# A change to a kernel

A Trainium2 kernel in Tile. Each change is traced through the code before it is run; then its result is given, and at the end why.

## The inputs

From the reference program:

~~~python
D_MODEL = 1024
BATCH = 1
SEQ = 1024
DEPTH = 1
DEC_BATCH = 8
DEC_SEQ = 8
PAST_LEN = 8192
PAGE_SIZE = 128
D_FF = 2816
POOL_WINDOWS = (2, 4, 8, 16)
N_POOL_GROUPS = 4
POOL_WIDTH = D_MODEL
POOL_GROUP = POOL_WIDTH // N_POOL_GROUPS
POOL_HIST = 16 - 1
SSD_EXPAND = 2
D_INNER = SSD_EXPAND * D_MODEL
SSD_HEAD_DIM = 64
N_SSD_HEADS = D_INNER // SSD_HEAD_DIM
N_SSD_GROUPS = 4
HEADS_PER_GROUP = N_SSD_HEADS // N_SSD_GROUPS
D_STATE = 128
CONV_WIDTH = 4
BC_DIM = N_SSD_GROUPS * D_STATE
CONV_DIM = D_INNER + 2 * BC_DIM
CHUNK = 128
N_BRANCHES = 2
IN_PROJ_DIM = POOL_WIDTH + D_INNER + CONV_DIM + N_SSD_HEADS + N_BRANCHES * D_MODEL
EPS = 1e-6
kernel_name = 'hybrid_pool_ssd_macaron_step'
~~~

The reference program's inputs, by name, type and shape:

~~~text
x_prompt: float32 [1, 1024, 1024]
x_sample: float32 [8, 8, 1024]
state_pool: float32 [1, 8, 15, 1024]
state_conv: float32 [1, 8, 3, 3072]
state_ssm: float32 [1, 8, 32, 64, 128]
norm_ffn1: float32 [1, 1024]
ffn1_w_in: float32 [1, 1024, 5632]
ffn1_w_out: float32 [1, 2816, 1024]
norm_mix: float32 [1, 1024]
w_in: float32 [1, 1024, 8224]
pool_w_group: float32 [1, 4, 256, 256]
pool_scale: float32 [1, 1024]
pool_w_out: float32 [1, 1024, 1024]
conv_w: float32 [1, 4, 3072]
conv_b: float32 [1, 3072]
dt_bias: float32 [1, 32]
a_log: float32 [1, 32]
d_skip: float32 [1, 32]
ssd_norm: float32 [1, 2048]
ssd_w_out: float32 [1, 2048, 1024]
w_o: float32 [1, 1024, 1024]
norm_ffn2: float32 [1, 1024]
ffn2_w_in: float32 [1, 1024, 5632]
ffn2_w_out: float32 [1, 2816, 1024]
norm_final: float32 [1024]
~~~

## The kernel

This version passes the check below. Parts that the changes do not touch are left out, as marked.

~~~python
from contextlib import ExitStack
import concourse.bass as bass
import concourse.tile as tile
from concourse import mybir
from concourse.masks import make_identity
from concourse._compat import with_exitstack
F32 = mybir.dt.float32
F32R = mybir.dt.float32r
I32 = mybir.dt.int32
AF = mybir.ActivationFunctionType
ALU = mybir.AluOpType
P = 128
D = 1024
KD = D // P
# ... lines 15 to 17 left out
NB, NT = 8, 8
NS = NB * NT
EPS = 1e-6
HIST = 15
CH = 128
NH, NG, HPG, HD, DS = 32, 4, 8, 64, 128
# ... lines 24 to 26 left out
HALVES = (0, 1)
NTOK = (512, 576)
PIECES = (((0, 512),), ((0, 288), (288, 576)), ((0, 256),), ((256, 576),))
HALF_OF = (0, 1, 1, 1)
NPAIR = (256, 288)
N_ACT, N_PAIR, N_BIG, N_PD = 42, 8, 3, 4
N_RAW, N_W = 6, 3
N_FX, N_S, N_PDF = 17, 4, 6
N_PLAIN, N_APART = (3, 2), 1
# ... lines 36 to 44 stand in the diff
R_WAIT = 0.5
F_Y = 0.5
X1_AT = 4.0
T_AT, T_PACE = 2.0, 1.5
TURN_AT, CONST_AT = 60.0, 40.0
# ... lines 50 to 62 left out
):
    nc = tc.nc
    V, S, T, G = nc.vector, nc.scalar, nc.tensor, nc.gpsimd
    dma = nc.sync.dma_start
    cp = ctx.enter_context(tc.tile_pool(name="const", bufs=1))
    sp = ctx.enter_context(tc.tile_pool(name="work", bufs=2))
    dp = ctx.enter_context(tc.tile_pool(name="dram", bufs=1, space=bass.MemoryType.DRAM))
# ... lines 70 to 73 left out
    def act(shape=(P, 576), dt=F32, name="a"):
        return sp.tile(list(shape), dt, tag="act", bufs=N_ACT, name=nm(name))
# ... lines 76 to 79 left out
    def open_stage(name, npd):
        st = ExitStack()
        stage["p"] = st.enter_context(tc.tile_pool(name=name, bufs=2))
        stage["ps"] = st.enter_context(tc.tile_pool(name=name + "_psum", bufs=8, space=bass.MemoryType.PSUM))
# ... lines 84 to 87 left out
    def small(shape, name="s", bufs=2, dt=F32, pool=None):
        return (pool or stage["p"]).tile(list(shape), dt, tag=name, bufs=bufs, name=nm(name))
    def fx(dt=F32, name="x"):
        if stage["name"] == "mix":
            return act((P, 576), dt, name)
        return stage["p"].tile([P, 592], dt, tag="fx", bufs=N_FX, name=nm(name))
# ... lines 94 to 98 left out
    class Chain:
        def __init__(self, gen, delay):
            self.gen, self.due, self.done = gen, pe[0] + delay, False
        def step(self):
            try:
                self.due = pe[0] + (next(self.gen) or 0.0)
# ... lines 105 to 107 left out
    def start(gen, delay=0.0):
        c = Chain(gen, delay)
# ... lines 110 to 120 left out
    def finish(c):
        while not c.done:
            c.step()
    def tick():
        while chains:
# ... lines 126 to 135 left out
    def const(shape, src, name):
        t = cp.tile(list(shape), F32, tag=name, name=name)
# ... lines 138 to 142 left out
    G.memset(ones, 1.0)
    mhalf = cp.tile([P, 8], F32, tag="mhalf", name="mhalf")
    G.memset(mhalf, -0.5)
# ... lines 146 to 174 left out
    tri_s = cp.tile([NS, NS], F32, tag="tri_s", name="tri_s")
    strict_s = cp.tile([NS, NS], F32, tag="strict_s", name="strict_s")
    bsel = cp.tile([NS, NB], F32, tag="bsel", name="bsel")
    bsel3 = cp.tile([96, 4], F32, tag="bsel3", name="bsel3")
    invcnt = cp.tile([P, 16], F32, tag="invcnt", name="invcnt")
    dtb = cp.tile([NH, 1], F32, tag="dtb", name="dtb")
    Abc = cp.tile([P, NH], F32, tag="Abc", name="Abc")
# ... lines 182 to 184 left out
    def load_consts():
        yield from load_cols(nr0, nr1)
        yield from load_cols(nr1, nr)
        for t, src in ((tri, c_tri), (strict, c_strict), (tri_s, c_tri_s), (strict_s, c_strict_s), (bsel, c_bsel),
                       (invcnt, c_invcnt.partition_broadcast(P)), (dtb, dt_bias[0].rearrange("(h o) -> h o", o=1)),
                       (Abc, a_log[0].partition_broadcast(P))):
            hold(t, late[1][:1, 0, :1])
            dma(t, src)
        dsk = d_skip[0].rearrange("(q h) -> h q", h=2)
        for hh in range(2):
            hold(Dcol[hh * HD :], late[1][hh * HD : hh * HD + 1, 0, :1])
            dma(Dcol[hh * HD : (hh + 1) * HD, :], dsk[hh].partition_broadcast(HD))
        for i in range(3):
            hold(bsel3[i * 32 :], late[1][i * 32 : i * 32 + 1, 0, :1])
            dma(bsel3[i * 32 : (i + 1) * 32, :], c_bsel[0:32, 0:4])
        yield 12
        S.activation(Abc, Abc, AF.Exp)
# ... lines 202 to 208 stand in the diff
    def spill(name, n):
        return [[dp.tile([P, NTOK[h]], F32, tag=f"{name}{h}_{k}", name=f"{name}{h}_{k}") for k in range(n)] for h in HALVES]
    convd, zd, gd, dhd, dld = (spill(*a) for a in (("cv", 24), ("zd", 16), ("gd", 16), ("dh", KD), ("dl", KD)))
    xnd = [dp.tile([P, NTOK[0]], F32, tag=f"xn{k}", name=f"xnd{k}") for k in range(KD)]
    dtp = [dp.tile([P, 576], F32, tag=f"dtp{h}", name=f"dtp{h}") for h in HALVES]
    ahead = {}
    def hold(t, src):
        G.tensor_copy(t[:1, :1], src)
    def load_w(w, k0, nk, c0, ncol=P, behind=None, keep=False):
# ... lines 218 to 231 left out
        raw, wh, wl = (sp.tile([P, 4 * P], d, tag=t, bufs=n, name=nm(t))[:, : nk * ncol]
                       for t, d, n in (("wraw", F32, N_RAW), ("wh", F32R, N_W), ("wl", F32R, N_W)))
        if behind is not None:
            hold(raw, behind)
        dma(raw.rearrange("p (k c) -> p k c", c=ncol),
            w[k0 * P : (k0 + nk) * P, c0 : c0 + ncol].rearrange("(k p) c -> p k c", p=P))
        with tc.high_priority(hp[0]):
            S.activation(wh, raw, AF.Copy)
            V.tensor_tensor(wl, raw, wh.bitcast(F32), op=ALU.subtract)
        if keep:
            to = [dp.tile([P, nk * P], F32, tag=nm("part"), name=nm("part")) for _ in range(2)]
# ... lines 243 to 247 left out
    def part(w, chunks, wait=PART_W, pace=PART_PACE):
        for k0, nk, c0 in chunks:
            t = fx(name="pr")[:, : nk * P]
            dma(t.rearrange("p (k c) -> p k c", c=P),
                w[k0 * P : (k0 + nk) * P, c0 : c0 + P].rearrange("(k p) c -> p k c", p=P))
            yield wait
            a = fx(F32R, "ph")[:, : nk * P]
            split(t, a, t.bitcast(F32R))
            to = [dp.tile([P, nk * P], F32, tag=nm("part"), name=nm("part")) for _ in range(2)]
# ... lines 257 to 259 left out
            yield pace
    def products(out, Wh, Wl, kk, cs, xs, k, nk):
        for ps_, (W, lo_) in enumerate(((Wh, False), (Wh, True), (Wl, False))):
            for (h, fh, fl), pts in zip(xs, out):
                X = (fl if lo_ else fh)[k]
                for pt, (a, b) in zip(pts, PIECES[h]):
                    mm(pt[:, : b - a], W[:, kk, cs], X[:, a:b],
                       start=(k == 0 and ps_ == 0), stop=(k == nk - 1 and ps_ == 2))
    def banks(xs, tag, name):
        return [[psum(tag, name) for _ in PIECES[x[0]]] for x in xs]
    def dense(w, rk0, nk, c0, xs, tag="pd", name="pd", keep=False):
        out = banks(xs, tag, name)
        for kb in range(0, nk, 4):
            n4 = min(4, nk - kb)
            wh, wl = load_w(w, rk0 + kb, n4, c0, keep=keep and xs[0][0] == 0)
            for kk in range(n4):
                products(out, wh, wl, kk, slice(0, P), xs, kb + kk, nk)
                tick()
        return out
    def dense2(w, rk0, c0, xs, tags=("pd", "pd"), name="pd"):
        wh, wl = load_w(w, rk0, 2, c0, 2 * P)
        for j in range(2):
            out = banks(xs, tags[j], name)
            for k in range(2):
                products(out, wh, wl, k, slice(j * P, (j + 1) * P), xs, k, 2)
            yield out
            tick()
    def split(src, hi, lo, scale=1.0):
        S.activation(hi, src, AF.Identity, scale=scale)
        if isinstance(scale, float) and scale == 1.0:
            V.tensor_tensor(lo, src, hi.bitcast(F32), op=ALU.subtract)
        else:
            V.scalar_tensor_tensor(lo, src, scale, hi.bitcast(F32), op0=ALU.mult, op1=ALU.subtract)
    def rsqrt(r, ss):
# ... lines 294 to 300 stand in the diff
        for i, x in enumerate(tiles):
            if i == 0:
                S.activation(s, x, AF.Square)
            else:
                q = act((P, N), name="sq")
                S.activation(q, x, AF.Square)
# ... lines 307 to 313 stand in the diff
            mm(pt[:n, c : c + 1], s[:, c * P : c * P + n], ones[:, 0:1])
        sm = small((P, 3, 5), "rsm", 2, pool=sp)
        v = sm[:, 2, :nch]
        if h == 1:
            G.memset(sm[:, 2, 4:5], 1.0)
        V.tensor_scalar(sm[:, 2, :4], pt[:, :4], 1.0 / count, EPS, op0=ALU.mult, op1=ALU.add)
        if h == 1:
            V.tensor_scalar(sm[:NS, 2, 4:5], pt[:NS, 4:5], 1.0 / count, EPS, op0=ALU.mult, op1=ALU.add)
        rsqrt(sm[:, 0, :nch], v)
        yield R_WAIT0
        r = act((P, N), name="r")
        pr = psum("ps", "prb")
        for c in range(4):
            along(pr[:, c * P : (c + 1) * P], sm[:, 0], c)
        S.copy(r[:, :512], pr)
        if h == 1:
            along(pt[:, 64:128], sm[:, 0], 4, NS)
            S.copy(r[:, 512:], pt[:, 64:128])
        yield R_WAIT
        out.append(r)
        yield 1.5
# ... lines 335 to 337 left out
    def func(out, pts, h, f, scale=1.0):
        for pt, (a, b) in zip(pts, PIECES[h]):
            S.activation(out[:, a:b], pt[:, : b - a], f, scale=scale)
    def wino_weights(w, ka, kb, nk, ca, cb, raws=None):
# ... lines 342 to 344 left out
        def add(a, b, op, name):
            t = stage["p"].tile([P, 4 * P], F32, tag="wsum", bufs=N_S, name=nm(name))[:, : nk * P]
            with tc.high_priority(hp[0]):
                G.tensor_tensor(t, a, b, op=op)
# ... lines 349 to 366 left out
    def wino_raw(w, ka, kb, nk, ca, cb):
        out = []
        for k0, c0 in ((ka, ca), (kb, ca), (ka, cb), (kb, cb)):
            raw = sp.tile([P, 4 * P], F32, tag="wraw", bufs=N_RAW, name=nm("wraw"))[:, : nk * P]
            dma(raw.rearrange("p (k c) -> p k c", c=P), w[k0 * P : (k0 + nk) * P, c0 : c0 + P].rearrange("(k p) c -> p k c", p=P))
            out.append(raw)
        return out
    def wino(weights, nk, xs, after):
        banks = [[None] * 3 for _ in xs]
        for (p, b), (wh, wl) in zip(PRODUCTS, weights):
            for i, (h, X) in enumerate(xs):
                n = NPAIR[h]
                new = banks[i][b] is None
                if new:
                    banks[i][b] = psum("pd", "pw" + p)
                out = banks[i][b][:, :n]
                if h == 0:
                    both = banks[i][b].rearrange("p (a b) -> p a b", a=2)
                    for k in range(nk):
                        x = X[p][k]
                        mm(both, wh[:, k, :], x, start=new and k == 0, stop=False, free=True)
# ... lines 388 to 391 left out
                for k in range(nk):
                    xh, xl = X[p][k]
                    for j, (W, x) in enumerate(((wh, xh), (wh, xl), (wl, xh))):
                        mm(out, W[:, k, :], x, start=new and k == 0 and j == 0, stop=k == nk - 1 and j == 2, free=True)
                after(p, i, banks[i])
                tick()
    def combine(h, xn, hi, lo, hl, X, pace):
# ... lines 399 to 404 left out
        def sub(out, a, b):
            G.tensor_tensor(out, a, b, op=ALU.subtract)
# ... lines 407 to 415 left out
        for i in range(4):
            a, b = xn[i], xn[4 + i]
            sub(a[:, s_], a[:, s_], a[:, f])
            t2 = fx(name="t2")[:, f]
# ... lines 420 to 422 left out
            yield pace
# ... lines 424 to 426 left out
            yield pace
        yield None
        for i in range(4):
# ... lines 430 to 432 left out
            yield pace
    def ffn_in(wi, ff, xs):
# ... lines 435 to 481 left out
                V.tensor_tensor(g1, B, o["t1"], op=ALU.add)
# ... lines 483 to 511 left out
    def operands(prep, plain):
        X, behind = [{}, {}], []
        for h in HALVES:
            finish(prep[h][0])
            x = prep[h][1][0]
            gen = combine(h, x[3], x[1], x[2], x[4], X[h], T_PACE)
# ... lines 518 to 528 left out
    def ffn(wi, wo, prep, after, half=None, side=None):
# ... lines 530 to 532 left out
        X = operands(prep, plain)
# ... lines 534 to 544 left out
        for h in HALVES:
            N = NTOK[h]
# ... lines 547 to 587 left out
    def load_x(h, out):
        N = NTOK[h]
# ... lines 590 to 616 left out
        dg = [dg[:, i * P : i * P + b[2]] for i, b in enumerate(blocks)]
        for i, (_, c0, c) in enumerate(blocks):
            V.tensor_scalar_mul(dg[i][:c, :c], ident[:c, :c], ss[:c, 2, i : i + 1])
        if h == 1:
            pq = psum("ps", "pxs")
            for k in range(KD):
                mm(pq[:, k * NS : (k + 1) * NS], raws[4][k // 4][:NS, (k % 4) * P : (k % 4 + 1) * P], dg[4][:NS, :NS])
        hi, lo, xn, hl = [None] * KD, [None] * KD, [None] * KD, [None] * KD
        for k in range(KD):
# ... lines 626 to 628 left out
            x = fx(name="xn") if k >= 4 else act((P, 576), name="xn")
            a, b, both = (act((P, 576), F32R, "hi"), act((P, 576), F32R, "lo"), None) if h else pair(576)
            g = cols[:, i_g1 + k : i_g1 + k + 1]
            S.activation(x[:, :512], pt, AF.Copy, scale=g)
            V.tensor_scalar_mul(a[:, :512], pt, g)
            if h == 1:
                ps_ = pq[:, k * NS : (k + 1) * NS]
                S.activation(x[:, 512:N], ps_, AF.Copy, scale=g)
                V.tensor_scalar_mul(a[:, 512:N], ps_, g)
            (G if k % 2 else V).tensor_tensor(b[:, :N], x[:, :N], a[:, :N].bitcast(F32), op=ALU.subtract)
# ... lines 639 to 641 left out
    def turn_x(h):
        for q in range(2):
            x = [fx(name="xr") for _ in range(4)]
            for src, c0, c in blocks_of(h):
                t = fx(name="xin2")
# ... lines 647 to 654 left out
            for k in range(4):
                dma(xspill[h][q * 4 + k], x[k][:, : NTOK[h]])
    def norm_parts(xt, h, gi, out, pace=1.0, away=None):
        N = NTOK[h]
        rr = []
        yield from rstd([t[:, :N] for t in xt], h, D, rr, pace)
        hi, lo, xn, hl = [], [], [], []
        for k in range(KD):
            x = fx(name="xn") if k >= 4 and not away else act((P, 576), name="xn")
            a, b, both = (act((P, 576), F32R, "hi"), act((P, 576), F32R, "lo"), None) if h else pair(576)
            V.scalar_tensor_tensor(x[:, :N], xt[k][:, :N], cols[:, gi + k : gi + k + 1], rr[0], op0=ALU.mult, op1=ALU.mult)
# ... lines 666 to 672 left out
            yield pace
# ... lines 674 to 676 left out
    def after1(h, xt):
# ... lines 678 to 680 left out
        for m in range(KD):
            dma(xspill[h][m], xt[m][:, : NTOK[h]])
        if h == 1:
            finish(prep1m[0][0])
            _, hi, lo, _, hl = prep1m[0][1][0]
            xn = [fx(name="xn") if k >= 4 else act((P, 576), name="xn") for k in range(KD)]
            for k in (0, 4, 1, 5, 2, 6, 3, 7):
                dma(xn[k][:, : NTOK[0]], xnd[k])
            prep1m[0][1][0] = (0, hi, lo, xn, hl)
            prep1m[1] = start(norm_parts(xt, 1, i_gm, o, 1.2), 0.5), o
    def mix_dt(h, xs):
        N = NTOK[h]
        nch = 4 + h
        n = nch * NH
        pd = dense(W, 0, KD, OFF_DT, xs, name="pdt")[0]
        dfm = fx(name="dfm")[:NH, :N]
        for pt, (a, b) in zip(pd, PIECES[h]):
            S.activation(dfm[:, a:b], pt[:NH, : b - a], AF.Identity, bias=dtb)
        def chain():
            yield 8
            pt = psum("ps", "pdtT")
            t1, t2, all_ = (fx(name="dt") for _ in range(3))
            x_ = t1[:, :160]
            if h == 1:
                G.memset(x_[:, 128:160], 0.0)
            for c in range(4):
                tr(pt[:, c * NH : (c + 1) * NH], dfm[:, c * P : (c + 1) * P], ident[:NH, :NH])
            if h == 1:
                tr(pt[:NS, 128:160], dfm[:, 512:576], ident[:NH, :NH])
            V.tensor_copy(x_[:, :128], pt[:, :128])
            if h == 1:
                V.tensor_copy(x_[:NS, 128:160], pt[:NS, 128:160])
            e, s, q, dA = t1[:, 160 : 160 + n], t1[:, 320 : 320 + n], t2[:, :n], t2[:, 160 : 160 + n]
            dt, acs, dtd, cd = all_[:, :n], all_[:, 160 : 160 + n], all_[:, 320:448], all_[:, 448:576]
            G.memset(all_[:, 128:160], 0.0)
            G.memset(all_[:, 288:320], 0.0)
            xx = x_[:, :n]
            S.activation(e, xx, AF.Abs)
            S.activation(e, e, AF.Exp, scale=-1.0)
# ... lines 720 to 729 left out
            V.tensor_tensor(dA.rearrange("p (c h) -> p c h", h=NH), dt.rearrange("p (c h) -> p c h", h=NH),
                            Abc.unsqueeze(1).broadcast_to([P, nch, NH]), op=ALU.mult)
            yield 16
            pa = psum("ps", "pacs")
            mm(pa[:, 0:128], tri, dA[:, :128])
            mm(pa[:, 128:256], strict, dA[:, :128])
# ... lines 736 to 746 stand in the diff
                ds_ = dA[:NS, 128:160]
                mm(ps_[:NS, 0:32], tri_s, ds_)
# ... lines 749 to 755 stand in the diff
                V.tensor_copy(sfm[:, 0:64], ps_[:NH, 64:128])
                S.activation(sfm[:, 64:72], ps_[:NH, 128:136], AF.Exp)
                dma(acs_sd, sfm[:, 0:64])
                dma(cd_sd, sfm[:, 64:72])
                dma(dtd_sd, q[:NS, 128:160])
            dma(dtp[h], all_[:, :576])
        return start(chain())
    uhist = cp.tile([P, KD, HIST], F32, tag="uhist", name="uhist")
    chist = cp.tile([P, 24, 3], F32, tag="chist", name="chist")
    W = w_in[0]
# ... lines 766 to 773 stand in the diff
        yield POST
    def post_z(h, i, x):
        S.activation(x, x, AF.Silu)
        dma(zd[h][i], x)
        yield POST
    def post_conv(h, ct, raw, new):
        N = NTOK[h]
        t = fx(name="ct")
        parts = [(t[:, :512], lambda j: raw[:, j : j + 512])]
        if h == 1:
            raws = small((P, NB, 3 + NT), "crs", 2)
            G.tensor_copy(raws[:, :, :3], hists["c"][:, ct, :].rearrange("p (b r) -> p b r", r=3))
            G.tensor_copy(raws[:, :, 3:], new)
            parts.append((t[:, 512:576].rearrange("p (b t) -> p b t", t=NT), lambda j: raws[:, :, j : j + NT]))
        w = [cols[:, i_cw[j] + ct : i_cw[j] + ct + 1] for j in range(4)]
        for o, f in parts:
            S.activation(o, f(0), AF.Identity, bias=cols[:, i_cb + ct : i_cb + ct + 1], scale=w[0])
        yield POST
        for j in range(1, 4):
# ... lines 793 to 800 stand in the diff
        w = 2 << (k // 2)
        cur = raw
        curs = smp[0] if h == 1 else None
        sh, q = 1, 0
        while sh < w:
            nx = fx(name="us")
            V.tensor_tensor(nx[:, 2 * sh - 1 : HIST + 512], cur[:, 2 * sh - 1 : HIST + 512],
# ... lines 808 to 814 stand in the diff
            cur = nx
            sh *= 2
        dd = fx(name="dd")
        V.scalar_tensor_tensor(dd[:, :512], cur[:, HIST : HIST + 512], 1.0 / w, raw[:, HIST : HIST + 512],
                               op0=ALU.mult, op1=ALU.subtract)
        if h == 0:
            V.tensor_tensor(dd[:, : w - 1], cur[:, HIST : HIST + w - 1], invcnt[:, : w - 1], op=ALU.mult)
            V.tensor_tensor(dd[:, : w - 1], dd[:, : w - 1], raw[:, HIST : HIST + w - 1], op=ALU.subtract)
# ... lines 823 to 829 stand in the diff
        dma(dld[h][k], dd[:, :N])
        yield POST
    def sample_hist():
        src = state_conv[0].rearrange("b r c -> (b r) c")
        hs = act((P, 576), name="hs").rearrange("p (i r) -> p i r", r=24)
        for q in range(6):
            t = fx(name="cin")
# ... lines 837 to 844 left out
    def done(kind, i, h, raw):
        H, N = BEFORE[kind], NTOK[h]
        if kind in "zg":
            post((post_z if kind == "z" else post_gate)(h, i, raw[:, :N]))
            return
        keep = (chist if kind == "c" else uhist)[:, i, :]
        if h == 0:
            G.memset(raw[:, :H], 0.0)
            G.tensor_copy(keep, raw[:, 512 : 512 + H])
        else:
            G.tensor_copy(raw[:, :H], keep)
        new = raw[:, H + 512 : H + 576].rearrange("p (b t) -> p b t", t=NT)
        smp = None
# ... lines 858 to 871 stand in the diff
    def state_out(kind, i, rows_):
        n = rows_.shape[1]
        def put():
            key = kind, (ct0(i) if kind == "c" else i // 2)
            if key not in outs:
                outs[key] = fx(name="so"), []
# ... lines 878 to 883 left out
            yield POST
# ... lines 885 to 892 left out
                    r1 = n - 64 + (b + 1) * NT
                    dma(new_s[0, b, (7 if kind == "u" else 0) :, cd_], t[r1 - last_ : r1, cs])
        post(put())
    def proj_pair(kind, ia, ib, xs):
# ... lines 897 to 903 stand in the diff
            t = act((P, 256), name="spin")
            dma(t[:120, :256], state_pool[0].rearrange("b r d -> (b r) d")[:, ia * P : ia * P + 256])
            def turn():
                for q, i in enumerate((ia, ib)):
                    smp = fx(name="urs")[:, :552].rearrange("p (q b r) -> p q b r", q=3, b=NB)
                    smp = [smp[:, q_] for q_ in range(3)]
                    pt = psum("ps", "puh")
                    tr(pt[:, :120], t[:120, q * P : (q + 1) * P], ident[:120, :120])
                    S.copy(smp[0][:, :, :HIST], pt[:, :120].rearrange("p (b r) -> p b r", r=HIST))
                    hists["u", i] = smp
            later(6.0, turn)
        def after(p, i, bk):
            h = xs[i][0]
# ... lines 917 to 923 stand in the diff
            a, b = o["a"], o["b"]
            af, as_, bf, bs = a[:, H : H + n], a[:, H + n : H + 2 * n], b[:, H : H + n], b[:, H + n : H + 2 * n]
            A, B, C = bk
            with tc.high_priority(HP):
# ... lines 928 to 932 left out
        def leave(p, h, n, o, af, as_, bf, bs, *bk):
# ... lines 934 to 951 left out
            else:
# ... lines 953 to 955 left out
                elif p == "2":
                    V.tensor_tensor(t, B, t, op=ALU.add)
                    G.tensor_tensor(af, t[:, f], t[:, s_], op=ALU.add)
# ... lines 959 to 962 left out
                elif p == "7":
                    V.tensor_tensor(t, A, t, op=ALU.add)
                    G.tensor_tensor(bs, t[:, f], t[:, s_], op=ALU.add)
                elif p == "3":
                    V.tensor_tensor(v, C, v, op=ALU.add)
                    G.tensor_tensor(as_, v[:, f], v[:, s_], op=ALU.add)
# ... lines 969 to 971 left out
        wino(wino_weights(W, 0, 4, 4, c0 + ia * P, c0 + ib * P), 4, xs, after)
    def in_proj(prep):
        dts = []
        def plain(x):
            h = x[0]
            dts.append(mix_dt(h, [x]))
            for i in range(N_GATE[h]):
                pg = dense(W, 0, KD, OFF_G0 + i * P, [x], name="pg0")[0]
                t = fx(name="t0")
                func(t, pg, h, AF.Tanh, 0.5)
                dma(gd[h][i], t[:, : NTOK[h]])
        X = operands(prep, plain)
        both = [(h, X[h]) for h in HALVES]
        last = [False]
        def worker():
            while work or not last[0]:
                if work and (last[0] or hurry[0] or work[0][0] <= pe[0]):
                    yield from work.pop(0)[1]
# ... lines 990 to 992 left out
        post(sample_hist())
# ... lines 994 to 996 left out
        for g in range(NG):
# ... lines 998 to 1006 left out
        for c_ in dts + [split_so, c]:
# ... lines 1008 to 1010 left out
    def load_d(h, k):
        out = []
        for src in (dhd, dld):
            t = act((P, NTOK[h]), F32R, "d")
# ... lines 1015 to 1026 left out
    def turn():
        for h in HALVES:
            yield from turn_x(h)
# ... lines 1030 to 1033 left out
    so_chunks = [(g * 4, 4, m * P) for g in range(NG) for m in range(KD)]
    def side():
        yield from part(ffn1_w_out[0], out01)
        yield from part(ffn2_w_in[0], [(kb, 4, c0 + ff * P) for ff in range(N_PLAIN[0]) for kb in (0, 4) for c0 in (0, FF)])
        yield from part(w_o[0], [(kb, 4, m * P) for m in range(KD) for kb in (0, 4)])
# ... lines 1039 to 1042 left out
    hstate = [None] * NG
    wg = pool_w_group[0]
    def reload(h):
        t = []
        for m in range(KD):
            x_ = act((P, NTOK[h]), name="xr")
# ... lines 1049 to 1051 left out
    early = {0: dict(enumerate(ahead_d)), 1: {}}
    def pool_branch(h):
        N = NTOK[h]
# ... lines 1055 to 1061 left out
        for gi in range(4):
# ... lines 1063 to 1065 left out
            for j, pg in enumerate(dense2(wg[gi], 0, 0, [(h, dh, dl)], ("pd", "pd"), name="pgm")):
# ... lines 1067 to 1080 left out
    def spread(Bf, xs4):
        out = []
        for i in range(2):
            tok = slice(512 + 32 * i, 544 + 32 * i)
            xr = act((P, 5, 96), name="xr")
            S.copy(xr[:, :4, :].rearrange("p j (r t) -> p j r t", r=3), xs4[:, :, tok].unsqueeze(2).broadcast_to([P, 4, 3, 32]))
            S.copy(xr[:, 4, :].rearrange("p (r t) -> p r t", r=3), Bf[:, tok].unsqueeze(1).broadcast_to([P, 3, 32]))
            out.append(xr)
        return out
    def sample_part(g, i, xr, dtd3):
# ... lines 1091 to 1095 left out
        V.tensor_tensor(xd.rearrange("p (h d) -> p h d", d=HD), px[:96, :].rearrange("p (h d) -> p h d", d=HD),
                        dtd3[:, i, g * HPG : (g + 1) * HPG].unsqueeze(2).broadcast_to([96, HPG, HD]), op=ALU.mult)
        S.activation(X3, xd, AF.Copy)
        V.tensor_tensor(X3[32:64], xd[32:64], X3[32:64].bitcast(F32), op=ALU.subtract)
        B3 = small((96, P), "B3", 1, F32R)
        S.activation(B3, pb[:96, :P], AF.Copy)
        V.tensor_tensor(B3[64:96], pb[64:96, :P], B3[64:96].bitcast(F32), op=ALU.subtract)
        bb = act((P, 4, P), F32R, "bblk")[:96]
        V.tensor_tensor(bb, B3.bitcast(F32).unsqueeze(1).broadcast_to([96, 4, P]),
# ... lines 1105 to 1111 stand in the diff
        tok = slice(t0, t0 + L)
        hc = c * NH + g * HPG
        hcs = slice(hc, hc + HPG)
        nq = 1 if smp else 2
        hq = HPG // nq
        abs_ = []
# ... lines 1118 to 1127 stand in the diff
            h0s.update({i: load_state(g, u) for i, u in enumerate(UNITS[:3])})
        yield
        px = psum("ps", "pxT")
        for j in range(4):
            tr(px[:L, j * P : (j + 1) * P], xs4[:, j, tok], ident)
        pb = psum("ps", "pcb")
        mm(pb[:L, 0:L], Bf[:, tok], Cf[:, tok])
        if not smp:
            tr(pb[:L, 128:256], Bf[:, tok], ident)
        cbm = small((P, P), "cbm", 2)
        V.tensor_tensor(cbm[:L, :L], pb[:L, :L], tri_s if smp else tri, op=ALU.mult)
        btok = None
        if not smp:
# ... lines 1141 to 1143 left out
        V.tensor_tensor(xp[:L, :].rearrange("p (h d) -> p h d", d=HD), px[:L, :].rearrange("p (h d) -> p h d", d=HD),
                        dt[:L, hcs].unsqueeze(2).broadcast_to([L, HPG, HD]), op=ALU.mult)
        if smp:
            xd = []
            for i, xr in enumerate(xrs):
                yield STEP_S
                xd.append(sample_part(g, i, xr, cdp[1]))
        else:
            xd = act((P, 512), name="xd")
            V.tensor_tensor(xd[:L, :].rearrange("p (h d) -> p h d", d=HD), px[:L, :].rearrange("p (h d) -> p h d", d=HD),
# ... lines 1154 to 1168 stand in the diff
        gp = g * 4 + u[0]
# ... lines 1170 to 1176 stand in the diff
        hc = c * NH + g * HPG
        hcs = slice(hc, hc + HPG)
        ysl = y4[:, :, tok]
        first = h == 0 and c == 0
        if smp:
# ... lines 1182 to 1190 left out
            yield STEP_S
            for i, (pr, bh) in enumerate(units):
                if i + 3 < len(units):
                    h0s[i + 3] = load_state(g, units[i + 3])
                hTs[pr], h0 = turn(h0s[i]), h0s.pop(i)
                gp = g * 4 + pr
                for b in range(4):
                    S.activation(h0[:, b, :], h0[:, b, :], AF.Copy, scale=cdp[0][:, gp, bh * 4 + b : bh * 4 + b + 1])
                yield STEP_S
                pn = psum("ps", "pnew")
                mm(pn, xd[bh][0][:, pr * P : (pr + 1) * P], xd[bh][1].rearrange("p b n -> p (b n)"))
                hv = h0.rearrange("p b n -> p (b n)")
# ... lines 1203 to 1208 stand in the diff
                        for b in range(4):
                            mm(po[b * 32 : (b + 1) * 32, q * P : (q + 1) * P], Cf[:, 512 + bh * 32 : 544 + bh * 32], hTs[q][:, b, :])
                    hTs = {}
                    yt = act((P, 512), name="yt")
                    S.copy(yt, po)
# ... lines 1214 to 1218 left out
                    e = ea[:, :, bh * 32 : (bh + 1) * 32].rearrange("p q (b t) -> p q b t", t=NT)
                    V.tensor_tensor(e, own, e, op=ALU.mult)
        elif not first:
            po = psum("ps", "pyo")
            for pr in range(4):
# ... lines 1224 to 1230 stand in the diff
        if first:
            V.tensor_tensor(ysl, ysl, pyv, op=ALU.add)
        else:
            if not smp:
                V.tensor_tensor(ea, po.rearrange("p (q l) -> p q l", l=L), ea, op=ALU.mult)
            V.tensor_tensor(ea, ea, pyv, op=ALU.add)
            G.tensor_tensor(ysl, ysl, ea, op=ALU.add)
    def ssd_st(h, g, c, a, dts):
        cd = dts[3]
        btok, xd = a[4], a[2]
        hc = c * NH + g * HPG
        hold = hstate[g]
        if c == 4:
            return None
        pst = psum("ps", "pst")
        mm(pst, btok, xd)
        hn_ = act((P, 512), name="hst")
        with tc.high_priority(HP_ST):
            if hold is None:
                S.copy(hn_, pst)
            else:
                G.tensor_tensor(hn_.rearrange("p (h d) -> p h d", d=HD), hold.rearrange("p (h d) -> p h d", d=HD),
                                cd[:, hc : hc + HPG].unsqueeze(2).broadcast_to([P, HPG, HD]), op=ALU.mult)
# ... lines 1254 to 1259 stand in the diff
        step = STEP[h]
# ... lines 1261 to 1281 stand in the diff
                tr(pt[:, j * P : (j + 1) * P], hstate[g][:, j * P : (j + 1) * P], ident)
            fo = act((P, 512), name="fin")
            S.copy(fo, pt)
            dma(new_ssm_p[0, 0, g * HPG : (g + 1) * HPG].rearrange("(q h) p n -> (h p) q n", h=2),
                fo.rearrange("p (q n) -> p q n", n=P))
    def gating(h, g, y4, zs, out):
        N = NTOK[h]
        for j in range(4):
# ... lines 1290 to 1296 stand in the diff
        for j in range(4):
            a, b, _ = pair(N, "yhl")
            V.tensor_tensor(y4[:, j, :N], y4[:, j, :N], rr[0], op=ALU.mult)
            split(y4[:, j, :N], a, b, cols[:, i_sn + g * 4 + j : i_sn + g * 4 + j + 1])
            yh.append(a)
            yl.append(b)
            yield GP[1]
# ... lines 1304 to 1306 left out
    def fetch(h, g):
        N = NTOK[h]
        Bf, Cf = (small((P, 576), "bc", 4)[:, :N] for _ in range(2))
        xs4 = big(name="xs4")
        dma(Bf, convd[h][16 + g])
        dma(Cf, convd[h][20 + g])
        for j in range(4):
            dma(xs4[:, j, :N], convd[h][4 * g + j])
        return Bf, Cf, xs4
    def fetch_dts(h):
        t = small((P, 576), "dts", 2)
        dma(t, dtp[h])
        n = (4 + h) * NH
        cdp = dtd3 = None
        if h == 1:
            dtd3 = small((96, 2, NH), "dtd3", 1)
            for i in range(3):
                dma(dtd3[i * 32 : (i + 1) * 32], dtd_sd.rearrange("(b t) h -> t b h", b=2))
            cdp = small((P, 16, NB), "cdp", 1)
            csrc = cd_sd.rearrange("(q h) b -> h q b", h=2)
            for hh in range(2):
                dma(cdp[hh * HD : (hh + 1) * HD], csrc[hh].partition_broadcast(HD))
        return [t[:, :n], t[:, 160 : 160 + n], t[:, 320:448], t[:, 448:576], (cdp, dtd3)]
    gated = {}
    def scan():
        todo = [(h, g) for h in HALVES for g in range(NG)]
        dts = [fetch_dts(0)]
        cur = fetch(*todo[0])
        for i, (h, g) in enumerate(todo):
            if (h, g) == (0, 1):
                dts.append(fetch_dts(1))
            nxt = fetch(*todo[i + 1]) if i + 1 < len(todo) else None
            yn, zs = [], []
            yield from ssd_group(h, g, *cur, dts[h], zs)
            gated[h, g] = start(gating(h, g, cur[2], zs, yn), GP[1]), yn
            cur = nxt
    cs = start(scan())
    def scanned(h, g):
        while (h, g) not in gated:
# ... lines 1346 to 1351 left out
    def ssd_out(h, gs, acc):
        yn = ynorm(h, gs)
        for m in range(KD):
            pb = dense(ssd_w_out[0], gs[0] * 4, 4 * len(gs), m * P, [yn], name="pso")[0]
            if gs[0] == 0:
                acc[m] = act((P, NTOK[h]), name="acc2")
            with tc.high_priority(HP_EV):
                for pt, (a, b) in zip(pb, PIECES[h]):
                    if gs[0] == 0:
                        S.copy(acc[m][:, a:b], pt[:, : b - a])
                    else:
                        V.tensor_tensor(acc[m][:, a:b], acc[m][:, a:b], pt[:, : b - a], op=ALU.add)
        freed[0] += len(gs)
    def merge(h, gs, acc):
        N = NTOK[h]
        t1 = [None] * KD
        merged = [0]
        def head():
            for m in range(KD):
                t1[m], ac = act((P, N), name="t1"), act((P, N), name="ac")
                dma(t1[m], gd[h][KD + m])
                dma(ac, accd[h][m])
                yield MP
                V.scalar_tensor_tensor(acc[m], t1[m], 1.0, acc[m], op0=ALU.add, op1=ALU.mult)
                G.tensor_tensor(acc[m], acc[m], ac, op=ALU.add)
# ... lines 1377 to 1380 left out
        for m in range(KD):
            pb = dense(ssd_w_out[0], gs[0] * 4, 4 * len(gs), m * P, [yn], name="pso")[0]
            while merged[0] <= m:
                ch.step()
            a_, b_ = act((P, N), F32R, "mh"), act((P, N), F32R, "ml")
# ... lines 1386 to 1392 stand in the diff
        freed[0] += len(gs)
        return mh, ml
    def out_proj(h, mh, ml):
        N = NTOK[h]
        out = []
        for ms in ((0, 1),) + tuple((m,) for m in range(2, KD)):
            po = [banks([(h,)], "pd", "pwo")[0] for _ in ms]
            xs = []
            for m in ms:
                x_ = act((P, N), name="x2")
                dma(x_, xspill[h][m])
                xs.append(x_)
# ... lines 1405 to 1410 left out
            for m, pts, x_ in zip(ms, po, xs):
# ... lines 1412 to 1419 left out
    for h in HALVES:
        pool_branch(h)
    for h in HALVES:
        acc = [None] * KD
        for gs in SETS[h][:-1]:
            ssd_out(h, gs, acc)
        mhl = merge(h, SETS[h][-1], acc)
# ... lines 1427 to 1436 left out
    prompt = [(h, y_prompt[0, (4 * h + i) * P : (4 * h + i + 1) * P, :], i * P, P) for h in HALVES for i in range(4)]
    sample = (1, y_sample.rearrange("b t d -> (b t) d"), 512, NS)
    parts = (prompt[:4], prompt[4:] + [sample])
    def turn_out(g, q, i, tag="ps"):
# ... lines 1441 to 1444 left out
        junk, t = fx(name="junk")[:, :512], act((P, 512), name="xtok")
# ... lines 1446 to 1448 left out
    def final_head(g):
        if not nfb:
            for q in range(2):
                nfb.append(act((P, 512), name="nfb"))
                dma(nfb[q], norm_final[q * 512 : (q + 1) * 512].partition_broadcast(P))
        fss.append(small((P, 4, 6), "fss", 2, pool=sp))
        if g == 1:
            G.memset(fss[g], 1.0)
# ... lines 1457 to 1460 left out
    def final(g):
# ... lines 1462 to 1472 left out
        for i, (_, dst, c0, n) in enumerate(parts[g]):
            for q in range(2):
                t = heads[g][q * nb + i]
                if (2 * i + q) % 5 < 2:
                    S.activation(t[:n], t[:n], AF.Copy, scale=ss[:n, 2, i : i + 1])
# ... lines 1478 to 1527 left out
    for i, (shape, dtype) in enumerate(_OUTS):
# ... lines 1529 to 1534 left out
~~~

## The check

Each version is built for the chip and then run in the instruction-level simulator with its race detector on. The run must end, and the outputs must be finite and agree with the reference within bounds. A version can fail by a data race, a semaphore race, a deadlock, NaN or inf, wrong values, a read of memory that it has not written, or a refusal by the build. The simulator fills memory that was never written with NaN and refuses most reads of bytes that still belong to an earlier tile. Tile gives a tile its slot at its first write; tiles of one tag take their slots in the order in which the code first writes them, while other ready work may be reordered; a deadlock over slots is found when the kernel is built.

## Change 1, to the kernel above

~~~diff
--- before.py
+++ after.py
@@ -36,9 +36,9 @@
 N_GATE = (6, 4)
 PRODUCTS = (("1", 0), ("2", 1), ("6", 0), ("5", 2), ("7", 0), ("3", 2), ("4", 0))
 STEP = (5.0, 3.8)
-STEP_S = 1.0
-POST, RIPE = 1.0, 3.0
-GP = (1.5, 1.2)
+STEP_S, Z_UNIT = 1.0, 4
+POST, RIPE, RIPE_2 = 1.0, 3.0, 1.5
+GP, G_WAIT = (1.5, 1.2), 2.5
 HN_AT, HN_PACE = 25.0, 2.0
 MP = 2.0
 R_WAIT0 = 3.5
@@ -202,7 +202,7 @@
         V.tensor_scalar_mul(Abc, Abc, -1.0)
     xspill = [[dp.tile([P, NTOK[h]], F32, tag=f"xs{h}_{m}", name=f"xspill{h}_{m}") for m in range(KD)] for h in HALVES]
     accd = [[dp.tile([P, NTOK[h]], F32, tag=f"ac{h}_{m}", name=f"accd{h}_{m}") for m in range(KD)] for h in HALVES]
-    acs_d = [dp.tile([4, NH, CH], F32, tag=f"acsd{h}", name=f"acsd{h}") for h in HALVES]
+    acs_d = [dp.tile([4, NG, 2, 4, CH], F32, tag=f"acsd{h}", name=f"acsd{h}") for h in HALVES]
     acs_sd = dp.tile([NH, NS], F32, tag="acssd", name="acssd")
     cd_sd = dp.tile([NH, NB], F32, tag="cdsd", name="cdsd")
     dtd_sd = dp.tile([NS, NH], F32, tag="dtdsd", name="dtdsd")
@@ -294,7 +294,7 @@
         G.tensor_tensor(r, ss, mhalf[: ss.shape[0], : ss.shape[1]], op=ALU.pow)
     def along(out, r, i, n=P):
         tr(out, r[:n, i : i + 1].broadcast_to([n, P]), ident[:n, :n])
-    def rstd(tiles, h, count, out, pace=1.0):
+    def rstd(tiles, h, count, out, pace=1.0, wait=0.0):
         N = NTOK[h]
         nch = 4 + h
         s = act((P, N), name="ssq")
@@ -307,7 +307,7 @@
                 V.tensor_tensor(s, s, q, op=ALU.add)
             if i % 2:
                 yield pace
-        yield 2.0 * max(pace, 0.75)
+        yield wait + 2.0 * max(pace, 0.75)
         pt = psum("ps", "pss")
         for c in range(nch):
             n = P if c < 4 else NS
@@ -736,11 +736,12 @@
             mm(pa[:, 256:384], ones, dA[:, :128])
             mm(pa[:, 384:512], dA[:, :128], tri)
             afm = t2[:, 320:448]
-            V.tensor_copy(acs[:, :128], pa[:, 0:128])
+            V.tensor_scalar_mul(acs[:, :128], pa[:, 0:128], -1.0)
             S.activation(dtd, pa[:, 128:256], AF.Exp)
             S.activation(cd, pa[:, 256:384], AF.Exp)
             V.tensor_copy(afm, pa[:, 384:512])
-            dma(acs_d[h].rearrange("c h l -> (c h) l"), afm)
+            for i in range(HPG):
+                dma(acs_d[h][:, :, i % 2, i // 2, :].rearrange("c g l -> (c g) l"), afm[i::HPG])
             V.tensor_tensor(dtd, dtd, dt[:, :128], op=ALU.mult)
             if h == 1:
                 ps_ = psum("ps", "pacss")
@@ -749,7 +750,7 @@
                 mm(ps_[:NS, 32:64], strict_s, ds_)
                 mm(ps_[:NH, 64:128], ds_, tri_s)
                 mm(ps_[:NH, 128:136], ds_, bsel)
-                V.tensor_copy(acs[:NS, 128:160], ps_[:NS, 0:32])
+                V.tensor_scalar_mul(acs[:NS, 128:160], ps_[:NS, 0:32], -1.0)
                 S.activation(q[:NS, 128:160], ps_[:NS, 32:64], AF.Exp)
                 V.tensor_tensor(q[:NS, 128:160], q[:NS, 128:160], dt[:NS, 128:160], op=ALU.mult)
                 sfm = t2[:NH, 448:576]
@@ -766,8 +767,8 @@
     BASE = {"c": OFF_X, "u": OFF_U, "z": OFF_Z, "g": OFF_G0}
     BEFORE = {"c": 3, "u": HIST, "z": 0, "g": 0}
     work, hists, poster, hurry = [], {}, [None], [False]
-    def post(gen):
-        work.append((pe[0] + RIPE, gen))
+    def post(gen, ripe=RIPE):
+        work.append((pe[0] + ripe, gen))
     def post_gate(h, i, x):
         S.activation(x, x, AF.Tanh, scale=0.5)
         dma(gd[h][i], x)
@@ -793,8 +794,10 @@
             for o, f in parts:
                 V.scalar_tensor_tensor(o, f(j), w[j], o, op0=ALU.mult, op1=ALU.add)
             yield POST
-        S.activation(t[:, :N], t[:, :N], AF.Silu)
-        dma(convd[h][ct], t[:, :N])
+        post(conv_out(h, ct, t[:, :N]), RIPE_2)
+    def conv_out(h, ct, t):
+        S.activation(t, t, AF.Silu)
+        dma(convd[h][ct], t)
         yield POST / 2
     def post_u(h, k, raw, smp):
         N = NTOK[h]
@@ -808,7 +811,7 @@
                             cur[:, sh - 1 : HIST + 512 - sh], op=ALU.add)
             if h == 1:
                 nxs = smp[1 + q]
-                V.tensor_tensor(nxs[:, :, 2 * sh - 1 :], curs[:, :, 2 * sh - 1 :],
+                G.tensor_tensor(nxs[:, :, 2 * sh - 1 :], curs[:, :, 2 * sh - 1 :],
                                 curs[:, :, sh - 1 : HIST + NT - sh], op=ALU.add)
                 curs, q = nxs, 1 - q
             yield POST
@@ -823,7 +826,8 @@
         else:
             V.scalar_tensor_tensor(dd[:, 512:576].rearrange("p (b t) -> p b t", t=NT), curs[:, :, HIST:], 1.0 / w,
                                    smp[0][:, :, HIST:], op0=ALU.mult, op1=ALU.subtract)
-        yield POST
+        post(u_out(h, k, dd, N), RIPE_2)
+    def u_out(h, k, dd, N):
         dh = fx(F32R, "dh")
         split(dd[:, :N], dh[:, :N], dd[:, :N].bitcast(F32R))
         dma(dhd[h][k], dh[:, :N].bitcast(F32))
@@ -858,14 +862,16 @@
         if kind == "c":
             if h == 1:
                 smp = new
+            post(post_conv(h, i, raw, smp))
+            if h == 1:
                 state_out(kind, i, raw[:, 512:579])
-            post(post_conv(h, i, raw, smp))
         else:
             if h == 1:
                 smp = hists.pop(("u", i))
                 G.tensor_copy(smp[0][:, :, HIST:], new)
+            post(post_u(h, i, raw, smp))
+            if h == 1:
                 state_out(kind, i, raw[:, 512:591])
-            post(post_u(h, i, raw, smp))
     outs = {}
     def ct0(i):
         return 16 + i % 4 if i >= 16 else i // 2
@@ -897,7 +903,7 @@
         H, c0 = BEFORE[kind], BASE[kind]
         out = {}
         hurry[0] = True
-        while len(work) > 4:
+        while len(work) > 5:
             poster[0].step()
         hurry[0] = False
         if kind == "u":
@@ -917,7 +923,8 @@
             n = NPAIR[h]
             f, s_ = slice(0, n), slice(n, 2 * n)
             if p == "1":
-                out[i] = {"a": fx(name="ra"), "b": fx(name="rb")}
+                new = act if len(xs) == 1 else fx
+                out[i] = {"a": new(name="ra"), "b": new(name="rb")}
                 if h == 0:
                     out[i].update(t=fx(name="t"), v=fx(name="v"))
             o = out[i]
@@ -1105,7 +1112,7 @@
                         bsel3.unsqueeze(2).broadcast_to([96, 4, P]), op=ALU.mult)
         return X3, bb
     def ssd_a(h, g, c, Bf, Cf, xs4, dts, h0s):
-        dt, acs, dtd, cd, cdp = dts
+        dt, nacs, dtd, cd, cdp = dts
         smp = c == 4
         L = NS if smp else CH
         t0 = 512 if smp else c * CH
@@ -1118,10 +1125,10 @@
         for q in range(nq):
             ab = act((P, hq, L), name="ab")
             if smp:
-                dma(ab, acs_sd[g * HPG : (g + 1) * HPG].partition_broadcast(P))
+                for hh in range(2):
+                    dma(ab[:, hh * 4 : hh * 4 + 4], acs_sd[g * HPG + hh : (g + 1) * HPG : 2].partition_broadcast(P))
             else:
-                r0 = g * HPG + q * hq
-                dma(ab, acs_d[h][c, r0 : r0 + hq].partition_broadcast(P))
+                dma(ab, acs_d[h][c, g, q].partition_broadcast(P))
             abs_.append(ab)
         if smp:
             xrs = spread(Bf, xs4)
@@ -1154,15 +1161,13 @@
                             dtd[:L, hcs].unsqueeze(2).broadcast_to([L, HPG, HD]), op=ALU.mult)
         G.tensor_tensor(xs4[:, :, tok], xs4[:, :, tok], Dcol[:, g * 4 : g * 4 + 4].unsqueeze(2).broadcast_to([P, 4, L]), op=ALU.mult)
         ea = act((P, 4, L), name="ea")
-        for q, ab in enumerate(abs_):
-            av = ab.rearrange("p (q h) l -> p q h l", h=2)
-            ev = ea[:, q * (hq // 2) : (q + 1) * (hq // 2), :]
-            for hh in range(2):
-                S.activation(ev[hh * HD : (hh + 1) * HD], av[hh * HD : (hh + 1) * HD, :, hh, :], AF.Exp)
-            for i in range(hq):
-                S.activation(ab[:L, i, :], ab[:L, i, :], AF.Relu, bias=acs[:L, hc + q * hq + i : hc + q * hq + i + 1], scale=-1.0)
-            S.activation(ab[:L], ab[:L], AF.Exp, scale=-1.0)
-            V.tensor_tensor(ab[:L], ab[:L], cbm[:L, :L].unsqueeze(1).broadcast_to([L, hq, L]), op=ALU.mult)
+        for hh in range(2):
+            av = abs_[0][:, hh * 4 : hh * 4 + 4] if smp else abs_[hh]
+            S.activation(ea[hh * HD : (hh + 1) * HD], av[hh * HD : (hh + 1) * HD], AF.Exp)
+            for i in range(4):
+                S.activation(av[:L, i, :], av[:L, i, :], AF.Exp, bias=nacs[:L, hc + 2 * i + hh : hc + 2 * i + hh + 1])
+            V.scalar_tensor_tensor(av[:L], av[:L], 1.0, cbm[:L, :L].unsqueeze(1).broadcast_to([L, 4, L]),
+                                   op0=ALU.min, op1=ALU.mult)
         return abs_, xp, xd, ea, btok, L, tok
     UNITS = [(pr, bh) for bh in range(2) for pr in range(4)]
     def load_state(g, u):
@@ -1170,7 +1175,7 @@
         t = act((P, 4, P), name="h0")
         dma(t, state_ssm[0, u[1] * 4 : u[1] * 4 + 4, 2 * gp : 2 * gp + 2].rearrange("b h p n -> (h p) b n"))
         return t
-    def ssd_b(h, g, c, a, hold, Cf, y4, dts, h0s):
+    def ssd_b(h, g, c, a, hold, Cf, y4, dts, h0s, zs):
         dt, acs, dtd, cd, cdp = dts
         abs_, xp, xd, ea, btok, L, tok = a
         smp = c == 4
@@ -1203,6 +1208,8 @@
                 V.tensor_tensor(hv, hv, pn, op=ALU.add)
                 dst = new_ssm_s[0, bh * 4 : bh * 4 + 4, 2 * gp : 2 * gp + 2].rearrange("b h p n -> (h p) b n")
                 dma(dst, h0)
+                if i == Z_UNIT:
+                    load_z(h, g, zs)
                 if pr == 3:
                     po = psum("ps", "pyos")
                     for q in range(4):
@@ -1224,7 +1231,7 @@
                 mm(po[:, pr * L : (pr + 1) * L], hold[:, pr * P : (pr + 1) * P], Cf[:, tok])
         py = psum("ps", "pyd")
         for i in range(HPG):
-            m_ = abs_[i // abs_[0].shape[1]][:L, i % abs_[0].shape[1], :]
+            m_ = abs_[0][:L, i % 2 * 4 + i // 2, :] if smp else abs_[i % 2][:L, i // 2, :]
             hh = slice((i % 2) * HD, (i % 2 + 1) * HD)
             mm(py[hh, (i // 2) * L : (i // 2 + 1) * L], xp[:L, i * HD : (i + 1) * HD], m_)
         pyv = py[:, : 4 * L].rearrange("p (q l) -> p q l", l=L)
@@ -1254,6 +1261,11 @@
                 V.tensor_tensor(hn_, hn_, pst, op=ALU.add)
         hstate[g] = hn_
         return hold
+    def load_z(h, g, zs):
+        for j in range(4):
+            z = act((P, NTOK[h]), name="z")
+            dma(z, zd[h][g * 4 + j])
+            zs.append(z)
     def ssd_group(h, g, Bf, Cf, xs4, dts, zs):
         y4 = xs4
         prev, h0s = None, {}
@@ -1261,21 +1273,18 @@
         for c in range(4 + h):
             ga = ssd_a(h, g, c, Bf, Cf, xs4, dts, h0s)
             next(ga)
-            if c == 3:
-                for j in range(4):
-                    z = act((P, NTOK[h]), name="z")
-                    dma(z, zd[h][g * 4 + j])
-                    zs.append(z)
+            if c == 3 and h == 0:
+                load_z(h, g, zs)
             yield step
             if prev:
                 prev += (ssd_st(h, g, *prev, dts),)
             a = yield from ga
             yield step
             if prev:
-                yield from ssd_b(h, g, *prev, Cf, y4, dts, h0s)
+                yield from ssd_b(h, g, *prev, Cf, y4, dts, h0s, zs)
             prev = (c, a)
         yield step
-        yield from ssd_b(h, g, *prev, ssd_st(h, g, *prev, dts), Cf, y4, dts, h0s)
+        yield from ssd_b(h, g, *prev, ssd_st(h, g, *prev, dts), Cf, y4, dts, h0s, zs)
         if h == 1:
             pt = psum("ps", "pfin")
             for j in range(4):
@@ -1290,7 +1299,7 @@
             (G if j % 2 and (h, g) != (1, NG - 1) else V).tensor_tensor(y4[:, j, :N], y4[:, j, :N], zs[j], op=ALU.mult)
             yield GP[0]
         rr = []
-        yield from rstd([y4[:, j, :N] for j in range(4)], h, 512, rr, GP[0])
+        yield from rstd([y4[:, j, :N] for j in range(4)], h, 512, rr, GP[0], G_WAIT)
         while h * NG + g - 2 >= freed[0]:
             yield 1.0
         yh, yl = [], []
@@ -1386,7 +1395,7 @@
             with tc.high_priority(HP_EV):
                 for pt, (a, b) in zip(pb, PIECES[h]):
                     V.scalar_tensor_tensor(t1[m][:, a:b], t1[m][:, a:b], 1.0, pt[:, : b - a], op0=ALU.add, op1=ALU.mult)
-            V.tensor_tensor(t1[m], t1[m], acc[m], op=ALU.add)
+            (V if h else G).tensor_tensor(t1[m], t1[m], acc[m], op=ALU.add)
             split(t1[m], a_, b_, 0.5)
             mh.append(a_)
             ml.append(b_)
~~~

### Trace

1. The diff, hunk by hunk.
- New constants Z_UNIT=4, RIPE_2=1.5, G_WAIT=2.5.
- acs_d (DRAM) goes from [4,32,128] to [4,4,2,4,128].
- rstd gains `wait`, a pacing term.
- mix_dt: acs is negated; afm goes out in eight DMAs from `afm[i::HPG]`; the sample acs is negated.
- post gains `ripe`; conv_out and u_out are split off and posted later (tag fx).
- post_u: the sample add moves to G.
- done: post_conv and post_u are queued before state_out.
- proj_pair: queue limit 5; ra, rb come from tag act when len(xs)==1.
- ssd_a: new ab loads and a new decay, `Exp` with bias nacs, then min 1 and mask.
- ssd_b: zs argument, load_z at unit 4, new m_ index.
- ssd_group: load_z at c==3 only for h==0.
- gating passes G_WAIT; merge's add moves to G for h=0.

2. Does acs_d hold the right heads? `mm(pa[:, 384:512], dA[:, :128], tri)` has dA columns (c h), so afm partition p = c*32 + g*8 + i. `afm[i::HPG]` picks p = i, i+8, ..., i+120, 16 rows, row j = c*4+g. The destination `acs_d[h][:, :, i % 2, i // 2, :]` merged as (c g): the g step is 2*4*128 = 1024, the c step 4096 = 4*1024, so the merge is uniform, 16 rows of 128. i=0 writes [.,.,0,0], i=3 writes [.,.,1,1], i=7 writes [.,.,1,3]. The eight DMAs cover all eight (parity, pair) cells once. The partition step of 8 is on dim 0. The Trainium skill, "DMA: Bandwidth & Descriptors", warns about partition steps in non-leading dims only; the one-row step rule belongs to compute operands. Whether the builder takes a step of 8 here, the Trainium skill does not say, so this stays open as a possible refusal.

3. Prompt read: `acs_d[h][c, g, q]` is [4,128], broadcast into ab (P,4,128). abs_[q][:, j] is head 2j+q of group g. Sample read: `acs_sd[g*8+hh : (g+1)*8 : 2]` gives 4 rows of 64 into `ab[:, hh*4 : hh*4+4]`; for g=3, hh=1 these are rows 25, 27, 29, 31, inside 32. Slot hh*4+j is head 2j+hh. Both sources are unnegated: afm and `sfm[:, 0:64]` are still plain copies.

4. ea. `S.activation(ea[hh*HD:(hh+1)*HD], av[hh*HD:...], AF.Exp)` gives ea[hh half, j] = exp(acs of head 2j+hh), which is the (h p) layout per pair j that `po` has. For hh=0 it reads partitions 0-63 of av before the in-place Exp lines; for hh=1 av is another tile (prompt) or other columns (sample). In the sample L=64, so the in-place work touches only partitions 0-63, while hh=1's ea reads 64-127. Both halves of ea are written, and Tile orders read before overwrite.

5. Bias and m_ indices. The bias column is hc+2i+hh, head 2i+hh. Last case: c=4, g=3 gives hc=152, column 152+6+1 = 159 of nacs, n=160, written by `tensor_scalar_mul(acs[:NS, 128:160], ...)` on the 64 partitions read. In ssd_b head i uses `abs_[i % 2][:L, i // 2]`, or slot `i % 2 * 4 + i // 2`; i=5 gives parity 1, pair 2, head 5. These agree with step 3. In ssd_b `acs` is unpacked under its old name; no printed line there uses it, and lines 1182 to 1190 are left out.

6. The decay. Partition s, column l. Old: Relu(acs[s] - acs[l]), then Exp with scale -1, so exp(min(0, acs[l]-acs[s])). The exponent was clamped before Exp and never positive. New: `S.activation(av[:L, i, :], av[:L, i, :], AF.Exp, bias=nacs[...])` computes exp(acs[l] - acs[s]) unclamped. For l >= s the exponent is at most 0 and the values match. Can the masked half overflow?

7. Sign and size for l < s. `Abc` is -exp(a_log), dt comes out of a softplus form (Abs, Exp; the rest is left out), so dA <= 0 and acs falls along the chunk. For l < s the exponent is the sum of |dA| over tokens l+1..s, positive. At l=0, s=127 it sums 127 terms. fp32 exp overflows above about 88.7, so a mean |dA| of 88.7/127 = 0.70 in any one of 32 heads and 8 chunks suffices. The draws of a_log and dt_bias are in setup_inputs, which is not printed. As arithmetic: |A|=10 needs mean dt of 0.07; |A|=1 needs 0.70, and softplus(0) is 0.69. Only when every head has small A and small dt together does the tile stay finite. The clamp before Exp was the line that bounded this, and it is removed.

8. What follows the overflow? `V.scalar_tensor_tensor(av, av, 1.0, cbm, op0=ALU.min, op1=ALU.mult)` gives min(inf,1)=1, times cbm, where cbm = pb * tri is 0 on the masked half. So 1*0 = 0 and no NaN is formed; the outputs would be right. But the inf is written to av by the activation and read by the next VectorE instruction. It is an inf on the way, produced in the first group with a fast head, possibly at h=0, g=0, c=0. Whether the simulator stops on a non-finite intermediate is not shown by any printed line; the failure class names inf on the way.

9. Sample chunk. acs there is per batch of 8 tokens (`tri_s`), so cross-batch differences span at most 8 terms. Overflow needs a mean |dA| above 11, far less likely than step 7.

10. load_z. h=0: called at c==3, before gating. h=1: called at `i == Z_UNIT` in the loop over units; UNITS has 8 entries, i runs 0..7, so i=4 occurs once in the smp ssd_b. zs holds four tiles before `gating` starts after ssd_group returns. The binding of `units` is in the left-out lines. For h=1 the four z tiles are taken later than before, which shortens their life in tag act.

11. The work queue. conv_out and u_out are posted from inside a generator that the worker runs; `while work or not last[0]` drains them after `last` is set. `work[0][0] <= pe[0]` looks only at the head, so a riper item behind waits, a delay and no more. `fetch` reads convd after in_proj finishes c (`for c_ in dts + [split_so, c]`). The tiles t and dd now live longer, with up to 5 items queued, against N_FX=17. The condition `len(xs) == 1` moves ra, rb to act (576 columns), where H=15 needs 15+576 = 591; that would overrun only for h=1 and kind u or c with one x, and the calls of proj_pair are left out. A slot count cannot be formed from the printed lines, so a build deadlock remains possible.

12. Engine moves. `G.tensor_tensor(nxs, curs, curs)` uses smp views of an fx tile, SBUF. `G.tensor_tensor(t1[m], t1[m], acc[m])` uses act tiles, SBUF, after the VectorE writes that read PSUM. No PSUM operand reaches GpSimd. post_conv and state_out's put only read raw, so swapping them alters no data.

13. Weighing. The indices close in steps 2 to 5 and 10. Build-time faults (the stepped DMA source, fx slots) would come first but are only possible. The unclamped Exp of step 6 runs on every schedule and writes inf into av once one head averages |dA| above 0.70 over a chunk, which plausible draws reach. The min keeps it out of the outputs, so a pass is possible if intermediates go unchecked or the draws are mild. The forecast is a stop on inf in ssd_a.

Verdict before the run: it produces NaN or inf (chance of passing: 40 in 100).

### Result

The version produced NaN or inf.

~~~text
NonfiniteError: dt.float32@ab_3239_17789_set+256:[[512, 128], [1, 128]]_acted has 180 nonfinite elements, 1.0986328125%
~~~

## Trying a fix

Step 6 found this fault. Rows of 512 are the prompt tile `ab` of four 128-column heads; offset 256 is `i` = 2. There 180 of 16384 elements left `Exp` nonfinite. A repair must bound the sum of `av` and `nacs` at 0 before that activation.

~~~diff
--- before.py
+++ after.py
@@ -1166,5 +1166,7 @@
             S.activation(ea[hh * HD : (hh + 1) * HD], av[hh * HD : (hh + 1) * HD], AF.Exp)
             for i in range(4):
-                S.activation(av[:L, i, :], av[:L, i, :], AF.Exp, bias=nacs[:L, hc + 2 * i + hh : hc + 2 * i + hh + 1])
+                V.tensor_scalar(av[:L, i, :], av[:L, i, :], nacs[:L, hc + 2 * i + hh : hc + 2 * i + hh + 1], 0.0,
+                                op0=ALU.add, op1=ALU.min)
+            S.activation(av[:L], av[:L], AF.Exp)
             V.scalar_tensor_tensor(av[:L], av[:L], 1.0, cbm[:L, :L].unsqueeze(1).broadcast_to([L, 4, L]),
                                    op0=ALU.min, op1=ALU.mult)
~~~

VectorE now adds the negated sum and takes the minimum with 0, so every exponent is at most 0 and `Exp` stays within 1, in prompt and sample chunks alike. On the causal half the values are unchanged. No tile is added, so slot counts stay. The remaining risks are `tensor_scalar` mixing a per-partition operand with an immediate, and a later fault in the moved `load_z` or the gating that the early stop hid. Passing is likely. Chance of passing: 84 in 100.

The patched version passed the check.

The run confirms that a bound before `Exp` removes the stop, in the simulator and not on a chip; the moved `load_z` and the gating passed with it, though no run tested them alone. The patch cures the fault. It gives up the bias folded into `Exp`: each head now takes a `V.tensor_scalar`, followed by one `Exp` for four heads. The later `ALU.min` is left without work. The demand above that a repair bound the sum at 0 is stricter than needed: any bound that keeps `Exp` finite would do, and `ALU.min` would then still clip to 1.

## Why change 1 failed

The rule comes from the message: the simulator refuses a non-finite activation result, even one that a later instruction masks. So the exponent has to be kept below the overflow of `Exp`, over the masked half as well.

The passing kernel was protected by `AF.Relu` with `bias=acs`, `scale=-1.0`, then `AF.Exp` with `scale=-1.0`.

By the code, min(inf, 1.0) is 1.0 and `cbm` is 0 on the masked half, so likely only the checker objects; a chip result is not run.

The trace in hindsight. Steps 6 to 8 decided it, and their account of the fault is right, but step 7 overstates one point: a head with a large A and a tiny dt also stays finite, since only the product counts. Step 8's "the failure class names inf on the way" reads more into the check than it prints: the check names NaN or inf, and that an intermediate counts was a guess, which the message settles. Step 11's "up to 5 items queued" is too low: `while len(work) > 5` bounds the queue only when `proj_pair` begins, and `done` posts more items after that.

Step 7 rested on the unprinted `setup_inputs` and softplus lines, and steps 5, 10 and 11 on left-out lines. The patched version keeps the negated acs, `afm[i::HPG]`, the new ab and m_ indices, `load_z` at `Z_UNIT`, the queue limit of 5, the `act` choice for ra and rb, and the GpSimd moves. The possible refusal of step 2 and the slot deadlock and 591-column overrun of step 11 therefore did not occur in the build or the simulator.

To carry over. When a change moves a clamp from before an `Exp` to after it, as in a masked decay exp(acs[l] - acs[s]), keep the exponent below the overflow of `Exp` on the masked half too. The simulator refuses inf in the activation's result even where a later min and mask remove it.
